# A change to a kernel

A Trainium2 kernel in raw Bass. Each change is traced through the code before it is run; then its result is given, and at the end why.

## The inputs

From the reference program:

~~~python
D_MODEL = 1024
BATCH = 1
SEQ = 256
DEPTH = 1
N_MIXERS = 2
RMS_EPS = 1e-5
SSD_EXPAND = 2
SSD_D_INNER = SSD_EXPAND * D_MODEL
SSD_HEADDIM = 64
SSD_N_HEADS = SSD_D_INNER // SSD_HEADDIM
SSD_N_GROUPS = 4
SSD_HEADS_PER_GROUP = SSD_N_HEADS // SSD_N_GROUPS
SSD_D_STATE = 128
SSD_D_CONV = 4
SSD_CHUNK = 128
SSD_GN = SSD_N_GROUPS * SSD_D_STATE
SSD_CONV_DIM = SSD_D_INNER + 2 * SSD_GN
SSD_IN_DIM = SSD_D_INNER + SSD_CONV_DIM + SSD_N_HEADS
DA_HEAD_DIM = 64
DA_N_HEADS = D_MODEL // (2 * DA_HEAD_DIM)
DA_Q_BLOCK = 128
MEM_LEN = 256
XA_N_HEADS = 4
XA_HEAD_DIM = D_MODEL // XA_N_HEADS
N_EXPERTS = 32
TOP_K = 4
D_FF = D_MODEL
SWIGLU_LIMIT = 7.0
SWIGLU_ALPHA = 1.702
MOE_BLOCK = 256
N_SSD_LAYERS = (DEPTH + N_MIXERS - 1) // N_MIXERS
N_DA_LAYERS = DEPTH // N_MIXERS
kernel_name = 'hybrid_ssd_diffattn_memxattn_moe'
~~~

The reference program's inputs, by name, type and shape:

~~~text
x: float32 [1, 256, 1024]
mem: float32 [1, 256, 1024]
mixer_norm: float32 [1, 1024]
xattn_norm: float32 [1, 1024]
mem_norm: float32 [1, 1024]
ffn_norm: float32 [1, 1024]
ssd_w_in: float32 [1, 1024, 5152]
ssd_conv_w: float32 [1, 4, 3072]
ssd_conv_b: float32 [1, 3072]
ssd_dt_bias: float32 [1, 32]
ssd_a_log: float32 [1, 32]
ssd_d: float32 [1, 32]
ssd_norm: float32 [1, 2048]
ssd_w_out: float32 [1, 2048, 1024]
da_w_qkv: float32 [0, 1024, 3072]
da_lambda_q1: float32 [0, 64]
da_lambda_k1: float32 [0, 64]
da_lambda_q2: float32 [0, 64]
da_lambda_k2: float32 [0, 64]
da_subln: float32 [0, 128]
da_w_o: float32 [0, 1024, 1024]
xa_w_q: float32 [1, 1024, 1024]
xa_w_kv: float32 [1, 1024, 2048]
xa_w_o: float32 [1, 1024, 1024]
moe_w_router: float32 [1, 1024, 32]
moe_b_router: float32 [1, 32]
moe_w_gate_up: float32 [1, 32, 1024, 2048]
moe_b_gate_up: float32 [1, 32, 2048]
moe_w_down: float32 [1, 32, 1024, 1024]
moe_b_down: float32 [1, 32, 1024]
final_norm: float32 [1024]
~~~

## The kernel

This version passes the check below. Parts that the changes do not touch are left out, as marked.

~~~python
from contextlib import ExitStack
import concourse.bass as bass
from concourse import mybir
F32 = mybir.dt.float32
F32R = mybir.dt.float32r
I32 = mybir.dt.int32
U32 = mybir.dt.uint32
ALU = mybir.AluOpType
ACT = mybir.ActivationFunctionType
AX_X = mybir.AxisListType.X
ds = bass.ds
P = 128
SEQ = 256
TC = SEQ // P
D = 1024
# ... lines 16 to 21 left out
NE, TOPK = 32, 4
SLOTS = 64
CHUNKS = SEQ // SLOTS
NCOL = NE * CHUNKS
DUMMY = NCOL
PAIRS = NE // 2
MAX_EXTRA = TOPK * SEQ // (SLOTS + 1)
# ... lines 29 to 31 left out
WP = 4096
EP = 2048
GP, DP = 4, 2
GR = 4
GJ = 2 * GP // GR
# ... lines 37 to 42 stand in the diff
          d_skip, ssd_norm, w_out, xa_w_q, xa_w_kv, xa_w_o, w_router, b_router, w_gate_up, b_gate_up,
          w_down, b_down, final_norm, out):
    with ExitStack() as ctx:
        def sb(name, shape, dt=F32):
            return ctx.enter_context(nc.sbuf_tensor(name, shape, dt))
        def sem(name):
            return ctx.enter_context(nc.semaphore(name))
# ... lines 50 to 58 left out
        def part(base, first, end, r=None, **sizes):
            v = base[:, first:end]
            return v.rearrange(r, **sizes) if r else v
# ... lines 62 to 66 left out
        odd_ring = nc.alloc_sbuf_tensor_at("odd_ring", [P, GP * WP], F32, offset=wring_at + 8 * WP)
# ... lines 68 to 102 left out
        g_ffn = part(sq, 0, D)
# ... lines 104 to 113 left out
        scatT = part(wring, 6144, 6400)
# ... lines 115 to 117 left out
        xn = part(wring, 0, 2048, r="p (t n) -> p t n", t=TC)
        gus = part(wring, 2048, 3072)
        gu = part(wring, 3072, 4096, r="p (a j h s) -> p a j h s", a=2, j=4, h=2)
        yg = part(wring, 2048, 4096, r="p (t n) -> p t n", t=TC)
        ysb = sb("ysb", [P, 512])
        state = ysb
        cst = sb("cst", [P, 4, P])
# ... lines 125 to 130 stand in the diff
        wrt = sb("wrt", [P, KD, NE])
        parT = sb("parT", [P, 168])
        convw_c, convb_c, g_mix, g_xa, g_mem, g_ssd, g_rt = 0, 96, 120, 128, 136, 144, 160
        bguT = sb("bguT", [P, NE * 16])
# ... lines 135 to 138 left out
        nrm = sb("nrm", [P, 6, 2])
        rst = sb("rst", [P, 6, 2])
# ... lines 141 to 152 left out
        mask4 = sb("mask4", [P, TC, NCOL])
        gate = sb("gate", [P, TC, NE])
# ... lines 155 to 158 left out
        nacx = mask4
# ... lines 160 to 164 left out
        col = sb("col", [P, 3])
        cnt = sb("cnt", [P, 3])
        pick = sb("pick", [P, 16])
        lst = sb("lst", [1, 48])
        lst_i = sb("lst_i", [1, 48], I32)
        ps_all = ctx.enter_context(nc.psum_tensor("ps", [P, 8 * 512], F32))
        ps = [ps_all[:, 512 * b:512 * (b + 1)] for b in range(8)]
        sums = ps_all[:, 4 * 512:8 * 512].rearrange("p (t n c) -> p t n c", n=2, t=TC)
        ld_x = [sem(f"ld_x{t}") for t in range(TC)]
        (ld_mem, ld_rows, ld_small, ld_bg, ld_g, ld_bdn, ld_wdt, ld_wrt, cst_step, cst_done) = (
            sem(n) for n in ("ld_mem", "ld_rows", "ld_small", "ld_bg", "ld_g", "ld_bdn", "ld_wdt",
                             "ld_wrt", "cst_step", "cst_done"))
        w_first = sem("w_first")
        w_ready = [sem(f"w_ready{s}") for s in range(3)]
        g_ready = [sem(f"g_ready{s}") for s in range(2 * GP)]
        d_ready = [sem(f"d_ready{s}") for s in range(DP)]
        dl_ready = [sem(f"dl_ready{s}") for s in range(4 * DP)]
        (par_ps, par_sb, std, normed, nt_ps, nt_dve, nt_act, dt_ps, dt_e, dt_s, da_ok, ac_ps,
         u_ps, conv_done, silu_done, z_ps, z_done, xs_ps, xs_done, bt_ps, bt_sb, dec_in, dec_ok) = (
            sem(n) for n in ("par_ps", "par_sb", "std", "normed", "nt_ps", "nt_dve",
# ... lines 185 to 187 left out
        acx_ok, rall_ok, l_ok = sem("acx_ok"), sem("rall_ok"), sem("l_ok")
        (prep_ps, cb_ok, exp_ok, mt_ok, main_ps, st_ok, xde_ok, y_read, u_ok, ssu_ok, kv_ps,
         kv_sb, stdu, un_ok, ut_ps, ut_hi, ut_lo, wo_ps, h_ok) = (
            sem(n) for n in ("prep_ps", "cb_ok", "exp_ok", "mt_ok", "main_ps", "st_ok",
                             "xde_ok", "y_read", "u_ok", "ssu_ok", "kv_ps", "kv_sb", "stdu", "un_ok", "ut_ps",
                             "ut_hi", "ut_lo", "wo_ps", "h_ok"))
        (q_ps, q_sb, sc_ps, nmax, pexp, pn_ok, pT_ps, pT_sb, pv_ps, pv_sb) = (
            sem(n) for n in ("q_ps", "q_sb", "sc_ps", "nmax", "pexp", "pn_ok", "pT_ps", "pT_sb", "pv_ps",
                             "pv_sb"))
        (rt_ps, lmax, rexp, mask_ok, gate_ok, rank_ps, cnt_ps, val_ok, pos_ps, pick_ok, lst_ps, lst_ok) = (
            sem(n) for n in ("rt_ps", "lmax", "rexp", "mask_ok", "gate_ok", "rank_ps", "cnt_ps", "val_ok",
                             "pos_ps", "pick_ok", "lst_ps", "lst_ok"))
        ld_gf, wh_ok, wl_ok, xz_hi, oh_ok = (
            sem(n) for n in ("ld_gf", "wh_ok", "wl_ok", "xz_hi", "oh_ok"))
        tap_ok = sem("tap_ok")
        dtT_ps, dtT_sb = sem("dtT_ps"), sem("dtT_sb")
        wo_half, gu_part = sem("wo_half"), sem("gu_part")
        hT_ps, hT_act, hT_dve, wrt_ok, lgT_ok, lg_ps, mask4_ok, first_ps, lim_ok = (
# ... lines 206 to 211 stand in the diff
        (hot_ok, gath_a, gath_b, xsa_ok, xsb_ok, gu_used, gus_act, gus_dve, t_ps, gate_b, up_b, sg_ok, act_ok, dn_used, y_ok,
         scat_ok, st_ps, sT_ok, fin_ps, stdf, o_ok, ld_out) = (
            sem(n) for n in ("hot_ok", "gath_a", "gath_b", "xsa_ok", "xsb_ok", "gu_used", "gus_act", "gus_dve", "t_ps", "gate_b",
                             "up_b", "sg_ok", "act_ok", "dn_used", "y_ok", "scat_ok", "st_ps", "sT_ok", "fin_ps",
# ... lines 216 to 269 left out
        def u_out(p, b, m):
            return ps[(0, 1, 6, 7)[2 * b + m]][:, 0:SEQ] if p == 0 else ps[2 * (p % 2) + b][:, SEQ * m:SEQ * (m + 1)]
# ... lines 272 to 275 left out
        def gu_slot(n):
            if n < GP:
                return slot(n)
            return part(odd_ring, WP * (n - GP), WP * (n - GP + 1))
        def gu_w(n):
            return gu_slot(n).rearrange("p (k n) -> p k n", k=2)
        def dn_w(s):
            return slot(GP + s).rearrange("p (k n) -> p k n", k=4)
        def dn_last(n):
            return gu_slot(n).rearrange("p (k n) -> p k n", k=4)
        def gu_group(odd, j):
            base = part(odd_ring, 0, GP * WP) if odd else part(ring, 0, GP * WP)
            return base[:, GS * WP * j:GS * WP * (j + 1)].rearrange("p (k n) -> p k n", k=GR)
        gu_rows = w_gate_up.rearrange("e (j p k) n -> e j p k n", p=P, k=GR)
        def gu_dram(e, s, k0, k1):
            return gu_rows[e, s // GS, :, 2 * (s % GS) + k0:2 * (s % GS) + k1, :]
        dn_dram = w_down.rearrange("e (s p k) n -> e s p k n", p=P, k=4)
        def load_gate_up(sp, e, odd, s):
            n = GP * odd + s
            sp.dma_start(gu_w(n), gu_dram(e, s, 0, 2)).then_inc(g_ready[n], 16)
        def load_down(sp, e, s):
            sp.dma_start(dn_w(s), dn_dram[e, s, :, :, :]).then_inc(d_ready[s], 16)
        def load_gate_up_row(sp, e, odd, s, kk):
            n = GP * odd + s
            sp.dma_start(gu_w(n)[:, kk:kk + 1, :], gu_dram(e, s, kk, kk + 1)).then_inc(g_ready[n], 16)
        def load_down_rows(sp, e, s, half):
            rows = slice(2 * half, 2 * half + 2)
# ... lines 303 to 313 stand in the diff
        @block.sync
        def _(sp):
            for t in range(TC):
                sp.dma_start(h[:, t, :], x[P * t:P * (t + 1), :]).then_inc(ld_x[t], 16)
# ... lines 318 to 346 left out
            sp.dma_start(g_ffn, ffn_norm.partition_broadcast(P)).then_inc(ld_g, 16)
# ... lines 348 to 359 left out
            sp.wait_ge(normed, 2 * 3 + TC)
# ... lines 361 to 364 left out
            for a in range(2):
                sp.wait_ge(gu_part, a + 1)
                sp.dma_start(gu_w(0)[:, 0:1, 1024 * a:1024 * (a + 1)],
                             gu_dram(2, 0, 0, 1)[:, :, 1024 * a:1024 * (a + 1)]).then_inc(g_ready[0], 16)
            for s in range(GP):
                if s:
                    sp.wait_ge(gu_part, s + 2)
                    load_gate_up_row(sp, 2, 0, s, 0)
# ... lines 373 to 380 stand in the diff
                for j in groups:
                    sp.wait_ge(gu_used, 2 * GP * i + (GP * (c - 2) + GS * (j + 1)))
                    load_gate_up_group(sp, e, c % 2, j)
            def reload_down(e, i, c):
# ... lines 385 to 406 stand in the diff
                sp.wait_ge(gu_used, GP * (NE - 2) + n + 1)
                for half in range(2):
                    rows = slice(2 * half, 2 * half + 2)
                    sp.dma_start(dn_last(n)[:, rows, :],
                                 dn_dram[NE - 2 + n // DP, n % DP, :, rows, :]).then_inc(dl_ready[2 * n + half], 16)
            sp.wait_ge(lst_ok, 1)
            extra = sp.value_load(lst_i[0:1, 32:33], min_val=0, max_val=MAX_EXTRA)
            with sp.If(extra > 0):
                sp.wait_ge(dn_used, DP * NE)
                with sp.Fori(0, EXTRA_PAIRS, 1) as q:
                    for c in range(2):
                        e = sp.value_load(lst_i[0:1, ds(2 * q + (16 + c), 1)], min_val=0, max_val=NE - 1)
                        reload_gate_up(e, q, NE + c)
                        reload_down(e, q, NE + c)
# ... lines 421 to 427 left out
        def _(pool):
# ... lines 429 to 434 left out
            nc.gpsimd.memset(ident, 0.0)
            settle(nc.gpsimd.memset(cst[:, 1:4, :], 1.0))
            nc.gpsimd.affine_select(out=ident, in_=ident, compare_op=ALU.not_equal, fill=1.0, base=0,
# ... lines 438 to 440 left out
            settle(nc.gpsimd.affine_select(out=stri, in_=stri, compare_op=ALU.is_gt, fill=0.0, base=0,
                                           pattern=[[1, P]], channel_multiplier=-1))
            settle(nc.gpsimd.iota(iota_i[:, :], pattern=[[0, 2], [1, SLOTS]], base=1, channel_multiplier=0))
            for chunk in range(CHUNKS):
                r = slice(NE * chunk, NE * (chunk + 1))
                settle(nc.gpsimd.iota(col_i[r, 0:1], pattern=[[0, 1]], base=NE * chunk - DUMMY, channel_multiplier=1))
                settle(nc.gpsimd.iota(col_i[r, 1:2], pattern=[[0, 1]], base=0, channel_multiplier=1))
                least = SLOTS * chunk if chunk else 2 * SEQ
                settle(nc.gpsimd.iota(col_i[r, 2:3], pattern=[[0, 1]], base=least, channel_multiplier=0))
            nc.gpsimd.tensor_copy(iota[:, :], iota_i[:, :])
            nc.gpsimd.tensor_copy(col[:, :], col_i[:, :]).then_inc(cst_done, 1)
            pool.wait_ge(acx_ok, 1)
            pool.wait_ge(z_ps, 6)
            for c in range(TC):
# ... lines 455 to 460 stand in the diff
            def take(n):
                pe.wait_ge(w_ready[wslot_of(n)], 16 * wloads(n))
                return wpiece(n)
            pe.wait_ge(cst_step, 1)
            for _ in range(WARM):
                mm(ps[0][:, 0:P], ones, ones, start=True, stop=True)
            pe.wait_ge(cst_step, 2)
            def parameters(t):
                pe.wait_ge(ld_rows, 112)
                tr(ps[7][:, 0:120], rows_a[0:120, :], ident[0:120, 0:120])
                tr(ps[7][:, 128:176], rows_b[0:48, :], ident[0:48, 0:48]).then_inc(par_ps, 1)
            def norm_transposes(n, src, bank0=0, filler=None):
                for t in range(TC):
                    pe.wait_ge(normed, 2 * n + t + 1)
                    for b in range(4):
                        for k in (2 * b, 2 * b + 1):
                            at_ = (k % 2) * SEQ + t * P
                            last = tr(ps[bank0 + b][:, at_:at_ + P], src[:, t, k * P:(k + 1) * P], ident)
# ... lines 479 to 486 left out
            def dt_and_biases():
                pe.wait_ge(ld_wdt, 16)
                for half in range(2):
                    for j in range(4):
                        last = mm(ps[4][HEADS * j:HEADS * (j + 1), 0:SEQ], wdt[:, 4 * half + j, :],
# ... lines 492 to 494 left out
                for n in range(4):
                    last = tr(ps[5][:, n * P:(n + 1) * P], bg_rows.rearrange("p (q j) -> p j q", j=4)[:, n, :], ident)
# ... lines 497 to 786 left out
            mm(ps[1][:, 0:NE], stri, mask[:, 0, :], start=True, stop=True)
            mm(ps[1][:, NE:2 * NE], stri, mask[:, 1, :], start=True, stop=False)
            mm(ps[1][:, NE:2 * NE], ones, mask[:, 0, :], start=False, stop=True).then_inc(rank_ps, 1)
            keep_warm(0, 2)
            pe.wait_ge(sums_ok, 1)
            G_BANK, D_BANK = 3, 2
            def first_gather(half, ms):
                for m in ms:
                    k = 4 * (m % 2) + 2 * (m // 2) + half
                    for t in range(TC):
                        last = mm(ps[(D_BANK, G_BANK)[half]][:, P * m:P * (m + 1)], xn[:, t, P * k:P * (k + 1)],
# ... lines 798 to 800 left out
            def gather_half(i, pair, half):
                if half == 0:
                    pe.wait_ge(hot_ok, i + (pair + 1))
                else:
                    pe.wait_ge(xsa_ok, i + (pair + 1))
                for m in range(4):
                    k = 4 * (m % 2) + 2 * (m // 2) + half
                    for t in range(TC):
                        last = mm(ps[G_BANK][:, P * m:P * (m + 1)], xn[:, t, P * k:P * (k + 1)],
                                  onehot[:, t, :, :], start=t == 0, stop=t == TC - 1)
                last.then_inc((gath_a, gath_b)[half], 1)
            def scatter_transpose(i, c):
                pe.wait_ge(scat_ok, 2 * i + c)
                for t in range(TC):
                    last = tr(ps[D_BANK][:, P * t:P * (t + 1)], scat[:, t, :], ident)
                last.then_inc(st_ps, 1)
            def gate_up(i, c, expert, first=False):
                for s in range(GP):
# ... lines 819 to 825 stand in the diff
                        for a in range(2):
                            for half in range(2):
                                c0 = 1024 * a + 512 * half
                                last = mm(ps[a][SLOTS * half:SLOTS * (half + 1), :], xs[:, m, c % 2, :],
                                          w[:, kk, c0:c0 + 512], start=s + kk == 0, stop=s + kk == GP)
                            if first and kk == 0 and (s == 0 or a == 1):
                                last.then_inc(gu_part, 1)
                        if first and s == 1 and kk == 0:
                            first_gather(1, (2, 3))
                    last.then_inc(gu_used, 1)
            def transposes(i, c):
                pe.wait_ge(gus_act, 2 * i + (c + 1))
                pe.wait_ge(gus_dve, 2 * i + (c + 1))
                for a in range(2):
                    for j in range(4):
                        c0 = 512 * a + P * j
                        last = tr(ps[a][:, P * j:P * (j + 1)], gus[:, c0:c0 + P], ident)
                    last.then_inc(t_ps, 1)
            def down(i, c):
                pe.wait_ge(act_ok, 2 * i + (c + 1))
                pe.wait_ge(sT_ok, 2 * i + (c + 1))
                for s in range(DP):
                    pe.wait_ge(d_ready[s], 32 * i + 16 * d_loads(s, c))
                    w = dn_w(s)
                    for kk in range(4):
                        k = 4 * s + kk
                        for half in range(2):
                            last = mm(ps[D_BANK][SLOTS * half:SLOTS * (half + 1), :], act[:, k, :],
                                      w[:, kk, 512 * half:512 * (half + 1)], start=k == 0, stop=k == KD - 1)
                    last.then_inc(dn_used, 1)
            def scatter(i, c, rows=scatT):
                pe.wait_ge(y_ok, 2 * i + (c + 1))
                for t in range(TC):
                    for half in range(2):
                        r = slice(SLOTS * half, SLOTS * (half + 1))
                        last = mm(ps[4 + 2 * t + half][:, :], rows[r, P * t:P * (t + 1)], ysb[r, :], start=False,
                                  stop=True, skip_group_check=True)
                return last
# ... lines 864 to 875 left out
            def last_experts(i):
                scatter_transpose(i, 1)
                pe.wait_ge(gate_b, 2 * i + 1)
                pe.wait_ge(up_b, 2 * i + 1)
                gate_up(i, 1, NE - 1)
                pe.wait_ge(act_ok, 2 * i + 1)
                pe.wait_ge(sT_ok, 2 * i + 1)
                last_down(0, D_BANK, act, (0,))
                transposes(i, 1)
                pe.wait_ge(scat_ok, 2 * i + 2)
                for t in range(TC):
                    last = tr(ps[G_BANK][:, P * t:P * (t + 1)], scat[:, t, :], ident)
                last.then_inc(st_ps, 1)
                last_down(0, D_BANK, act, (1, 2, 3))
                pe.wait_ge(sT_ok, 2 * i + 2)
                pe.wait_ge(act_ok, 2 * i + 2)
                last_down(1, G_BANK, act_last, (0, 1))
# ... lines 893 to 948 stand in the diff
                    gather_half(q, PAIRS, 0)
                    gather_half(q, PAIRS, 1)
                    for c in (NE, NE + 1):
                        pe.wait_ge(gate_b, 2 * q + c)
                        pe.wait_ge(up_b, 2 * q + c)
                        gate_up(q, c, c)
                        transposes(q, c)
                        scatter_transpose(q, c + 1)
                        down(q, c)
                        scatter(q, c)
                tr(ps[0][:, 0:P], ident, ident).then_inc(extra_ps, 1)
        @block.scalar
        def _(act_):
            def fn(out_, in_, func, **kw):
                return nc.scalar.activation(out_, in_, func, **kw)
# ... lines 964 to 967 left out
            def norm_stats(n, src, junk):
                for t in range(TC):
# ... lines 970 to 973 left out
                    fn(junk[:, t, :], src[:, t, :], ACT.Square, accum_out=nrm[:, n, t:t + 1])
                    act_.drain()
                    fn(nrm[:, n, t:t + 1], nrm[:, n, t:t + 1], ACT.Sqrt, bias=eps[:, 0:1],
                       scale=1.0 / D).then_inc(std, 1)
# ... lines 978 to 980 left out
            def first_rows():
                for k in (2, 3, 6, 7):
                    act_.wait_ge(nt_ps, k // 2 + 1)
                    fn(xT[:, k, :], ps[2 + k // 2][:, SEQ * (k % 2):SEQ * (k % 2 + 1)], ACT.Copy,
                       scale=parT[:, g_mix + k:g_mix + k + 1]).then_inc(nt_act, 1)
            def w_hi(n, half):
# ... lines 987 to 992 left out
                fn(hi, raw_, ACT.Copy).then_inc(wh_ok, 1)
# ... lines 994 to 1000 left out
            fn(xz[0], xT[:, :, :], ACT.Copy).then_inc(xz_hi, 1)
# ... lines 1002 to 1054 left out
            fn(btok, ps[7][:, :].rearrange("p (g n) -> p g n", g=GROUPS), ACT.Copy).then_inc(bt_sb, 1)
# ... lines 1056 to 1062 left out
            def state_out(i):
                if i % 2 == 0:
                    act_.wait_ge(main_ps, i + 1)
                    fn(state[:, :], ps[6][:, :], ACT.Copy).then_inc(st_ok, 1)
            def kv_out(i):
                act_.wait_ge(kv_ps, i + 1)
                src = ps[KV_BANK[i]][:, :]
                if i < 4:
                    fn(kT[:, 2 * i:2 * i + 2, :], src.rearrange("p (m s) -> p m s", m=2),
                       ACT.Copy).then_inc(kv_sb, 1)
                else:
                    n = (i - 4) // 2
                    fn(vv[:, i % 2, 512 * n:512 * (n + 1)], src, ACT.Copy).then_inc(kv_sb, 1)
# ... lines 1076 to 1141 left out
            for hd in range(XH):
                act_.wait_ge(pv_ps, hd + 1)
                fn(xo[hd // 2][0][:, 2 * (hd % 2):2 * (hd % 2) + 2, :], ps[hd][:, :].rearrange("p (m s) -> p m s", m=2),
                   ACT.Copy).then_inc(oh_ok, 1)
            w_hi(W_O + 1, 0)
            w_hi(W_O + 1, 1)
            def first_out(half):
                act_.wait_ge((first_ps, gath_b)[half], 1)
                fn(xs[:, 4 * half:4 * half + 4, :, :].rearrange("p m j c -> p (m j c)"), ps[2 + half][:, :],
                   ACT.Copy).then_inc((xsa_ok, xsb_ok)[half], 1)
            def tokens_out(i, pair, half):
                act_.wait_ge((gath_a, gath_b)[half], i + (pair + half))
                fn(xs[:, 4 * half:4 * half + 4, :, :].rearrange("p m j c -> p (m j c)"), ps[3][:, :],
                   ACT.Copy).then_inc((xsa_ok, xsb_ok)[half], 1)
            def scatter_out(i, c):
                act_.wait_ge(st_ps, 2 * i + c)
                fn(scatT[:, :], ps[2][:, 0:SEQ], ACT.Copy).then_inc(sT_ok, 1)
            def gate_out(i, c):
                act_.wait_ge(gu_used, 2 * GP * i + GP * (c + 1))
                fn(gus[:, 0:512].rearrange("p (j q) -> p j q", j=4), ps[0][:, :].rearrange("p (q j) -> p j q", j=4),
                   ACT.Copy).then_inc(gus_act, 1)
# ... lines 1163 to 1165 left out
            def down_out(i, c):
                act_.wait_ge(dn_used, 2 * DP * i + DP * (c + 1))
                fn(ysb[:, :], ps[2][:, :], ACT.Copy).then_inc(y_ok, 1)
            def hT_out(t):
                act_.wait_ge(hT_ps, 2 * t + 1)
                fn(xr[:, 0:4, P * t:P * (t + 1)], ps[2 * t][:, :].rearrange("p (k s) -> p k s", k=4),
                   ACT.Copy).then_inc(hT_act, 1)
            def sum_in(n, t):
                return fn(ps[4 + 2 * t + n][:, :], h[:, t, 512 * n:512 * (n + 1)], ACT.Copy)
# ... lines 1175 to 1178 left out
            fn(xn[:, 1, 0:512], h[:, 1, 0:512], ACT.Square, accum_out=nrm[:, 5, 0:1])
            act_.drain()
            fn(nrm[:, 5, 1:2], nrm[:, 5, 0:1], ACT.Identity, bias=eps[:, 0:1], scale=1.0 / D)
            sum_in(0, 1)
            act_.wait_ge(h_ok, 7)
            fn(xn[:, 0, :], h[:, 0, :], ACT.Square, accum_out=nrm[:, 3, 0:1])
            act_.drain()
            fn(nrm[:, 3, 0:1], nrm[:, 3, 0:1], ACT.Sqrt, bias=eps[:, 0:1], scale=1.0 / D).then_inc(std, 1)
# ... lines 1187 to 1190 left out
            fn(xn[:, 1, 512:1024], h[:, 1, 512:1024], ACT.Square, accum_out=nrm[:, 3, 1:2])
            act_.drain()
            fn(nrm[:, 3, 1:2], nrm[:, 3, 1:2], ACT.Sqrt, bias=nrm[:, 5, 1:2], scale=1.0 / D).then_inc(std, 1)
            sum_in(1, 1).then_inc(sums_ok, 1)
            act_.wait_ge(rt_ps, 1)
            fn(lgT, ps[0][:, 0:SEQ], ACT.Copy).then_inc(lgT_ok, 1)
            act_.wait_ge(lmax, 1)
            for t in range(TC):
                last = fn(gate[:, t, :], lg[:, t, :], ACT.Exp, bias=gsum[:, t, 0:1])
            last.then_inc(rexp, 1)
            first_out(0)
# ... lines 1202 to 1209 stand in the diff
                down_out(i, c - 1)
                sigmoid(i, c)
                if gathers:
                    tokens_out(i, 1, 1)
# ... lines 1214 to 1224 stand in the diff
                act_.wait_ge(dn_used, 2 * DP * i + DP * (c + 1))
                fn(ysb[:, :], ps[bank][:, :], ACT.Copy).then_inc(y_ok, 1)
            scatter_out(PAIRS - 1, 1)
            gate_out(PAIRS - 1, 1)
            act_.wait_ge(st_ps, NE)
            fn(scatT_last[:, :], ps[3][:, 0:SEQ], ACT.Copy).then_inc(sT_ok, 1)
            sigmoid(PAIRS - 1, 1)
            last_down_out(PAIRS - 1, 0, 2)
            last_down_out(PAIRS - 1, 1, 3)
            with act_.If(extra > 0):
                with act_.Fori(0, EXTRA_PAIRS, 1) as q:
                    tokens_out(q, PAIRS, 0)
                    tokens_out(q, PAIRS, 1)
# ... lines 1238 to 1245 left out
            for t in range(TC):
                if t:
                    act_.wait_ge(yg_ok, 1)
                fn(xn[:, t, :].rearrange("p (n c) -> p n c", n=2), sums[:, t, :, :], ACT.Square,
                   accum_out=nrm[:, 4 + t, 0:1]).then_inc(fsum, 1)
                act_.drain()
                fn(rst[:, 4, t:t + 1], nrm[:, 4 + t, 0:1], ACT.Sqrt, bias=eps[:, 0:1],
                   scale=1.0 / D).then_inc(stdf, 1)
            act_.wait_ge(r_ok, 1)
            fn(h[:, 1, 512:1024], yg[:, 1, 512:1024], ACT.Copy, scale=rst[:, 5, 1:2]).then_inc(o_last, 1)
        @block.vector
        def _(dve):
            v = nc.vector
            def norm_chunk(n, t, dst, src, gains=None):
                dve.wait_ge(std, 2 * n + t + 1)
                v.reciprocal(rst[:, n, t:t + 1], nrm[:, n, t:t + 1])
                dve.drain()
                norm_apply(n, t, dst, src, gains)
            def norm_apply(n, t, dst, src, gains):
                if gains is None:
                    v.tensor_scalar(dst[:, t, :], src[:, t, :], rst[:, n, t:t + 1], None,
                                    ALU.mult).then_inc(normed, 1)
                else:
                    v.scalar_tensor_tensor(out=dst[:, t, :].rearrange("q (k p) -> q k p", k=GR),
                                           in0=src[:, t, :].rearrange("q (p k) -> q k p", k=GR), scalar=rst[:, n, t:t + 1],
                                           in1=gains.rearrange("q (p k) -> q k p", k=GR), op0=ALU.mult,
                                           op1=ALU.mult).then_inc(normed, 1)
            def first_rows():
                for k in (0, 1, 4, 5):
                    dve.wait_ge(nt_ps, k // 2 + 1)
                    v.tensor_scalar(xT[:, k, :], ps[2 + k // 2][:, SEQ * (k % 2):SEQ * (k % 2 + 1)],
                                    parT[:, g_mix + k:g_mix + k + 1], None, ALU.mult).then_inc(nt_dve, 1)
# ... lines 1278 to 1318 left out
            v.tensor_copy(dtT, ps[4][:, 0:SEQ]).then_inc(dtT_sb, 1)
# ... lines 1320 to 1381 left out
            def group_row(i):
                g, c = i // 2, i % 2
                v.tensor_scalar(lrow[:, i % 2, :], nacx[:, c, :], ingrp[:, g:g + 1], None, ALU.mult).then_inc(l_ok, 1)
# ... lines 1385 to 1400 left out
            for n in range(8):
# ... lines 1402 to 1411 left out
                v.tensor_tensor(by_head(yb[:, t, cs]), by_head(ps[4 + t][:, :]), spread(small[:, 2, hs]),
                                ALU.mult).then_inc(xs_done, 1)
            w_lo(KV_PIECE[0], 1)
            def decays(i):
                g, c = i // 2, i % 2
                dve.wait_ge(prep_ps, i + 1)
                v.tensor_tensor(cbm[:, i % 2, :], ps[4][:, 0:P], tri, ALU.mult).then_inc(cb_ok, 1)
                if i + 2 < 2 * GROUPS:
                    group_row(i + 2)
            def state_rows(g):
# ... lines 1422 to 1424 left out
                v.tensor_tensor(by_head(xde), by_head(xd[:, 0, gs]), spread(dec[:, 0, hs]),
                                ALU.mult).then_inc(xde_ok, 1)
            def weigh(i):
                dve.wait_ge(exp_ok, i + 1)
                dve.wait_ge(cb_ok, i + 1)
                v.scalar_tensor_tensor(out=mt[:, i % 2, :, :], in0=mt[:, i % 2, :, :], scalar=1.0,
                                       in1=cbm[:, i % 2, :].unsqueeze(1).to_broadcast([P, HPG, P]), op0=ALU.min,
                                       op1=ALU.mult).then_inc(mt_ok, 1)
# ... lines 1433 to 1436 left out
            for i in range(2 * GROUPS):
# ... lines 1438 to 1450 left out
                v.tensor_tensor(yb[:, c, gs], yb[:, c, gs], ps[5][:, :], ALU.add).then_inc(y_read, 1)
# ... lines 1452 to 1455 left out
                v.tensor_tensor(yb[:, c, gs], yb[:, c, gs], zs[:, c, gs], ALU.mult).then_inc(u_ok, 1)
# ... lines 1457 to 1463 left out
            def u_norm(i):
                g, c = i // 2, i % 2
                gs = slice(GW_ * g, GW_ * (g + 1))
                v.tensor_scalar(yb[:, c, gs], yb[:, c, gs], rsu[:, i:i + 1], None, ALU.mult).then_inc(un_ok, 1)
# ... lines 1468 to 1490 left out
            def add_out(first, t, step=1):
                for n in range(2):
                    dve.wait_ge(wo_ps, first + (2 * t + n if step == 1 else t + step * n))
                    r = h[:, t, 512 * n:512 * (n + 1)]
                    v.tensor_tensor(r, r, ps[4 + 2 * n + t][:, :], ALU.add).then_inc(h_ok, 1)
# ... lines 1496 to 1519 left out
            for hd in range(XH):
                dve.wait_ge(pexp, hd + 1)
                v.reciprocal(att[:, 2, 2 * hd:2 * hd + 2], att[:, 1, 2 * hd:2 * hd + 2])
                dve.drain()
                for t in range(TC):
                    n = 2 * hd + t
                    v.tensor_scalar(pr[:, t, hd, :], pr[:, t, hd, :], att[:, 2, n:n + 1], None,
                                    ALU.mult).then_inc(pn_ok, 1)
# ... lines 1528 to 1540 left out
            v.tensor_tensor(wrt[:, :, :], wrt[:, :, :], parT[:, g_rt:g_rt + KD].unsqueeze(2).to_broadcast([P, KD, NE]),
                            ALU.mult).then_inc(wrt_ok, 1)
            v.memset(rank[:, :, NCOL:NCOL + 4], -1.0)
            dve.wait_ge(ld_g, 16)
# ... lines 1545 to 1548 left out
            def add_part(n, t):
                dve.wait_ge(wo_ps, 7 + 2 * n + t)
                r = h[:, t, 512 * n:512 * (n + 1)]
                v.tensor_tensor(r, r, ps[4 + 2 * t + n][:, :], ALU.add).then_inc(h_ok, 1)
            add_part(0, 0)
            add_part(0, 1)
            add_part(1, 0)
            add_part(1, 1)
            hT_out(0)
# ... lines 1558 to 1564 stand in the diff
                v.scalar_tensor_tensor(out=lg[:, t, :], in0=ps[2][:, NE * t:NE * (t + 1)], scalar=rst[:, 3, t:t + 1],
                                       in1=b_rt[:, :], op0=ALU.mult, op1=ALU.add)
            dve.drain()
            for t in range(TC):
                v.max(mx8[:, t, :], lg[:, t, :])
            dve.drain()
            v.tensor_scalar(gsum[:, :, 0], mx8[:, :, 0], -1.0, None, ALU.mult).then_inc(lmax, 1)
            v.memset(mx8[:, :, TOPK:8], 3e38)
            dve.drain()
            for t in range(TC):
# ... lines 1575 to 1582 stand in the diff
            dve.drain()
            v.tensor_tensor(onehot[:, :, :, :], iota[:, 0:SLOTS].unsqueeze(1).unsqueeze(1).to_broadcast([P, TC, 2, SLOTS]),
                            rank[:, :, 0:2].unsqueeze(3).to_broadcast([P, TC, 2, SLOTS]),
                            ALU.is_equal).then_inc(hot_ok, 1)
            dve.drain()
            dve.wait_ge(rexp, 1)
            v.tensor_tensor(gate[:, :, :], gate[:, :, :], mask[:, :, :], ALU.mult)
            dve.drain()
            v.tensor_reduce(gsum[:, :, 1], gate[:, :, :], AX_X, ALU.add)
            dve.drain()
            v.reciprocal(gsum[:, :, 0], gsum[:, :, 1])
# ... lines 1594 to 1599 left out
            def scatter_rows(column, expert):
                for t in range(TC):
                    last = v.tensor_scalar(scat[:, t, :], iota[:, :], rank[:, t, ds(column, 1)],
                                           gate[:, t, ds(expert, 1)], ALU.is_equal, ALU.mult)
                last.then_inc(scat_ok, 1)
            def up_out(i, c):
                dve.wait_ge(gu_used, 2 * GP * i + GP * (c + 1))
                v.tensor_copy(gus[:, 512:1024].rearrange("p (j q) -> p j q", j=4),
                              ps[1][:, :].rearrange("p (q j) -> p j q", j=4)).then_inc(gus_dve, 1)
            def swiglu(i, c, expert, out=act):
                b4 = bguT[:, ds(expert * 16, 16)].rearrange("p (a h j) -> p a j h", a=2, h=2)
                for a in range(2):
                    dve.wait_ge(t_ps, 4 * i + (2 * c + a + 1))
                    v.tensor_tensor(gu[:, a, :, :, :], ps[a][:, :].rearrange("p (j h s) -> p j h s", j=4, h=2),
                                    b4[:, a, :, :].unsqueeze(3).to_broadcast([P, 4, 2, SLOTS]),
                                    ALU.add).then_inc((gate_b, up_b)[a], 1)
# ... lines 1616 to 1619 left out
                v.scalar_tensor_tensor(out=gu[:, 1, :, :, :], in0=gu[:, 1, :, :, :], scalar=1.0,
                                       in1=gu[:, 0, :, :, :], op0=ALU.add, op1=ALU.mult)
                dve.drain()
                dve.wait_ge(sg_ok, 2 * i + (c + 1))
                v.tensor_tensor(out[:, :, :].rearrange("p (h j) s -> p j h s", h=2), gu[:, 1, :, :, :],
                                sg[:, :, :, :], ALU.mult).then_inc(act_ok, 1)
            v.tensor_tensor(gate[:, :, :], gate[:, :, :], gsum[:, :, 0].unsqueeze(2).to_broadcast([P, TC, NE]),
                            ALU.mult).then_inc(gate_ok, 1)
            dve.drain()
            scatter_rows(0, 0)
            for t in range(TC):
                last = v.tensor_copy(mask4[:, t, :].rearrange("p (c e) -> p c e", e=NE),
                                     mask[:, t, :].unsqueeze(1).to_broadcast([P, CHUNKS, NE]))
            last.then_inc(mask4_ok, 1)
            for chunk in range(1, CHUNKS):
                v.tensor_scalar(rank[:, :, NE * chunk:NE * (chunk + 1)], rank[:, :, 0:NE], -1.0 * SLOTS * chunk, None,
# ... lines 1636 to 1642 stand in the diff
                    one_hot(1, 2 * i + 3).then_inc(hot_ok, 1)
# ... lines 1644 to 1670 stand in the diff
            with dve.If(extra > 0):
                with dve.Fori(0, EXTRA_PAIRS, 1) as q:
                    columns = [dve.value_load(lst_i[0:1, ds(2 * q + j, 1)], min_val=0, max_val=DUMMY)
                               for j in range(2)]
                    dve.wait_ge(gath_b, q + PAIRS)
                    one_hot(0, columns[0])
                    one_hot(1, columns[1]).then_inc(hot_ok, 1)
                    for j in range(2):
                        c = NE + j
                        expert = dve.value_load(lst_i[0:1, ds(2 * q + (16 + j), 1)], min_val=0, max_val=NE - 1)
                        dve.wait_ge(st_ps, 2 * q + c)
                        scatter_rows(columns[j], expert)
                        up_out(q, c)
                        swiglu(q, c, expert)
# ... lines 1685 to 1687 left out
            for t in (1, 0):
                if t == 0:
                    dve.wait_ge(fsum, 1)
                v.tensor_tensor(yg[:, t, :].rearrange("p (n c) -> p n c", n=2), sums[:, t, :, :],
                                g_fin.rearrange("p (n c) -> p n c", n=2), ALU.mult).then_inc(yg_ok, 1)
            for t in range(TC):
                dve.wait_ge(stdf, t + 1)
                r = v.reciprocal(rst[:, 5, t:t + 1], rst[:, 4, t:t + 1])
# ... lines 1696 to 1698 left out
                for n in range(2 - t):
                    v.tensor_scalar(h[:, t, 512 * n:512 * (n + 1)], yg[:, t, 512 * n:512 * (n + 1)],
                                    rst[:, 5, t:t + 1], None, ALU.mult).then_inc(o_ok, 1)
# ... lines 1702 to 1721 left out
~~~

## The check

Each version is built for the chip and then run in the instruction-level simulator with its race detector on. The run must end, and the outputs must be finite and agree with the reference within bounds. A version can fail by a data race, a semaphore race, a deadlock, NaN or inf, wrong values, a read of memory that it has not written, or a refusal by the build. The simulator fills memory that was never written with NaN and refuses most reads of bytes that still belong to an earlier tile. The race detector takes semaphore waits and drains, with what follows from them, as order. Queue order serves between TensorE's matmuls and transposes, except in the row-tile case below; on another engine it does not order a compute instruction's write after an earlier compute instruction's read, whatever the distance. It also counts as data races, when nothing orders them, two engines on one PSUM bank and 32-partition quadrant, reads included; two matmuls from different row tiles of one tiling mode into one bank and quadrant; and two Pool instructions in which different Q7 cores both read or both write the same 16 partitions, the cores being counted from each operand's start partition. A wait on an engine's compute instruction covers its earlier compute instructions. Most reads of SBUF or PSUM bytes last written under another tensor's name are refused, padding included.

## Change 1, to the kernel above

~~~diff
--- before.py
+++ after.py
@@ -37,6 +37,8 @@
 GS = GR // 2
 RSLOTS = 8
 MIDDLE = 8
+BY_PIECES = (3, 4, 31)
+AHEAD = ((0, 4), (25, 2), (26, 0))
 HSLOTS = 4
 WARM = 17
 def build(nc, x, mem, mixer_norm, xattn_norm, mem_norm, ffn_norm, w_in, conv_w, conv_b, dt_bias, a_log,
@@ -125,6 +127,7 @@
         ident, tri, stri, ones = (cst[:, n, :] for n in range(4))
         wdt_f, wdt_at = big("wdt", KD * HEADS)
         wdt = part(wdt_f, 0, KD * HEADS, r="p (k h) -> p k h", k=KD)
+        gateT = part(wdt_f, 0, SEQ)
         lrow = nc.alloc_sbuf_tensor_at("lrow", [P, TC, P], F32R, offset=wdt_at)
         by8 = sb("by8", [P, HPG])
         ingrp = sb("ingrp", [P, GROUPS])
@@ -206,6 +209,7 @@
             sem(n) for n in ("hT_ps", "hT_act", "hT_dve", "wrt_ok", "lgT_ok", "lg_ps", "mask4_ok", "first_ps",
                              "lim_ok"))
         wq_ok = sem("wq_ok")
+        rst_ok = sem("rst_ok")
         sums_ok, extra_ps = sem("sums_ok"), sem("extra_ps")
         r_ok, o_last, yg_ok, fsum = sem("r_ok"), sem("o_last"), sem("yg_ok"), sem("fsum")
         hot_first, gT_ps, gT_ok = sem("hot_first"), sem("gT_ps"), sem("gT_ok")
@@ -303,11 +307,16 @@
             sp.dma_start(dn_w(s)[:, rows, :], dn_dram[e, s, :, rows, :]).then_inc(d_ready[s], 16)
         def load_gate_up_group(sp, e, odd, j):
             sp.dma_start(gu_group(odd, j), gu_rows[e, j, :, :, :]).then_inc(g_ready[GP * odd + GS * j], 16)
-        def g_loads(n, c):
-            extra = (0 if n == GP + 1 else 1) if n >= GP else 0 if c < 2 else 1 if n else 2
-            if n % GS == 0:
-                return c // 2 + 1 + extra
-            return min(c // 2, 1) + 1 + extra + (1 if n >= GP and c >= NE - 1 else 0)
+        def transfers(n, e):
+            if e % 2 != n // GP:
+                return 0
+            if e == 1:
+                return 1 if n == GP + 1 else 2
+            if e == 2:
+                return 2 if n else 3
+            return 1 if e == 0 or e in BY_PIECES or n % GS == 0 else 0
+        def g_loads(n, e):
+            return sum(transfers(n, x) for x in range(e + 1))
         def d_loads(s, c):
             return (c + 1 if c < NE else c - 1) + (1 if s == 0 else 0)
         block = ctx.enter_context(nc.Block())
@@ -373,8 +382,8 @@
                 sp.wait_ge(gu_used, s + 1)
                 load_gate_up_row(sp, 2, 0, s, 1)
             sp.dma_start(bdn[0:NE, :], b_down).then_inc(ld_bdn, 16)
-            def reload_pieces(e):
-                for s in range(GP):
+            def reload_pieces(e, pieces_):
+                for s in pieces_:
                     sp.wait_ge(gu_used, GP * (e - 2) + s + 1)
                     load_gate_up(sp, e, e % 2, s)
             def reload_gate_up(e, i, c, groups=range(GJ)):
@@ -385,22 +394,16 @@
                 for s in range(DP):
                     sp.wait_ge(dn_used, 2 * DP * i + (DP * (c - 1) + s + 1))
                     load_down(sp, e, s)
-            reload_pieces(3)
-            reload_down(1, 0, 1)
-            reload_gate_up(4, 0, 4)
-            reload_down(2, 0, 2)
-            with sp.Fori(1, PAIRS - 4, 1) as i:
-                for c in (1, 2):
-                    reload_gate_up(2 * i + (c + 2), i, c + 2)
-                    reload_down(2 * i + c, i, c)
-            reload_gate_up(NE - 5, 0, NE - 5, range(0, GJ // 2))
-            reload_down(NE - 7, 0, NE - 7)
-            reload_gate_up(NE - 5, 0, NE - 5, range(GJ // 2, GJ))
-            for e in range(NE - 6, NE - 3):
-                reload_down(e, 0, e)
-                reload_gate_up(e + 2, 0, e + 2)
-            reload_down(NE - 3, 0, NE - 3)
-            reload_pieces(NE - 1)
+            for c in range(1, NE - 2):
+                e = c + 2
+                ahead = [n for first, n in AHEAD if c >= first][-1]
+                for part_, s0, s1 in ((0, 0, ahead), (1, ahead, GP)):
+                    if part_:
+                        reload_down(c, 0, c)
+                    if e in BY_PIECES:
+                        reload_pieces(e, range(s0, s1))
+                    else:
+                        reload_gate_up(e, 0, e, range(s0 // GS, s1 // GS))
             sp.wait_ge(cnt_ps, 1)
             sp.dma_start(g_fin, final_norm.partition_broadcast(P)).then_inc(ld_gf, 16)
             for n in range(2 * DP):
@@ -455,6 +458,14 @@
                 nc.gpsimd.tensor_tensor(rall[:, c, :, :], by8[:, :].unsqueeze(2).to_broadcast([P, HPG, P]),
                                         acx[:, c, :].unsqueeze(1).to_broadcast([P, HPG, P]),
                                         ALU.mult).then_inc(rall_ok, 1)
+            pool.wait_ge(ld_g, 16)
+            pool.wait_ge(std, 2 * 3 + TC)
+            nc.gpsimd.tensor_tensor(xn[:, 1, :].rearrange("q (k p) -> q k p", k=GR),
+                                    h[:, 1, :].rearrange("q (p k) -> q k p", k=GR),
+                                    g_ffn.rearrange("q (p k) -> q k p", k=GR), ALU.mult)
+            pool.drain()
+            pool.wait_ge(rst_ok, 1)
+            nc.gpsimd.tensor_scalar(xn[:, 1, :], xn[:, 1, :], rst[:, 3, 1:2], None, ALU.mult).then_inc(normed, 1)
         @block.tensor
         def _(pe):
             mm, tr = nc.tensor.matmul, nc.tensor.transpose
@@ -819,7 +830,8 @@
                     if s % 2 == 0:
                         pe.wait_ge((xsa_ok, xsb_ok)[s // 2], i + (c // 2 + 1))
                     n = GP * (c % 2) + s
-                    pe.wait_ge(g_ready[n], 16 * i + 16 * g_loads(n, c) if n % GS == 0 else 16 * g_loads(n, expert))
+                    pe.wait_ge(g_ready[n], 16 * i + 16 * (g_loads(n, expert) - (expert - c) // 2) if n % GS == 0 else
+                               16 * g_loads(n, expert))
                     w = gu_w(n)
                     for kk in range(2):
                         m = 4 * (s // 2) + 2 * kk + s % 2
@@ -893,56 +905,70 @@
                 scatter(i, 0)
                 last_down(1, G_BANK, act_last, (2, 3))
                 scatter(i, 1, scatT_last).then_inc(fin_ps, 1)
-            def regular(i, c, expert, gathers=True):
-                scatter_transpose(i, c)
-                pe.wait_ge(gate_b, 2 * i + c)
-                pe.wait_ge(up_b, 2 * i + c)
-                gate_up(i, c, expert)
-                if gathers:
-                    gather_half(i, 1, 0)
-                down(i, c - 1)
-                transposes(i, c)
-                scatter(i, c - 1)
-                if gathers:
-                    gather_half(i, 1, 1)
-            def biases_and_list():
+            def turn_gate():
                 pe.wait_ge(gate_ok, 1)
+                pe.wait_ge(xsb_ok, MIDDLE + 2)
                 for t in range(TC):
-                    last = tr(ps[D_BANK][0:NE, P * t:P * (t + 1)], gate[:, t, :], ident)
+                    last = tr(ps[G_BANK][0:NE, P * t:P * (t + 1)], gate[:, t, :], ident)
                 last.then_inc(gT_ps, 1)
+            def biases_and_counts():
                 pe.wait_ge(gT_ok, 1)
                 pe.wait_ge(ld_bdn, 16)
                 for n in range(2):
                     for t in range(TC):
-                        mm(ps[4 + 2 * t + n][:, :], scatT[0:NE, P * t:P * (t + 1)],
+                        mm(ps[4 + 2 * t + n][:, :], gateT[0:NE, P * t:P * (t + 1)],
                            bdn[0:NE, 512 * n:512 * (n + 1)], start=False, stop=True, skip_group_check=True)
                 pe.wait_ge(mask4_ok, 1)
                 for t in range(TC):
-                    last = mm(ps[D_BANK][:, 256:257], mask4[:, t, :], ones[:, 0:1], start=t == 0, stop=t == TC - 1)
+                    last = mm(ps[G_BANK][:, 256:257], mask4[:, t, :], ones[:, 0:1], start=t == 0, stop=t == TC - 1)
                 last.then_inc(cnt_ps, 1)
+            def places():
                 pe.wait_ge(val_ok, 1)
-                mm(ps[D_BANK][:, 258:259], stri, cnt[:, 0:1], start=True, stop=True).then_inc(pos_ps, 1)
+                mm(ps[G_BANK][:, 258:259], stri, cnt[:, 0:1], start=True, stop=True).then_inc(pos_ps, 1)
+            def overflow_list():
                 pe.wait_ge(pick_ok, 1)
-                mm(ps[D_BANK][0:1, 272:288], col[:, 0:1], pick[:, :], start=True, stop=True)
-                mm(ps[D_BANK][0:1, 288:304], col[:, 1:2], pick[:, :], start=True, stop=True)
-                mm(ps[D_BANK][0:1, 304:305], cnt[:, 0:1], ones[:, 0:1], start=True, stop=True).then_inc(lst_ps, 1)
-                pe.wait_ge(lst_ok, 1)
+                mm(ps[G_BANK][0:1, 272:288], col[:, 0:1], pick[:, :], start=True, stop=True)
+                mm(ps[G_BANK][0:1, 288:304], col[:, 1:2], pick[:, :], start=True, stop=True)
+                mm(ps[G_BANK][0:1, 304:305], cnt[:, 0:1], ones[:, 0:1], start=True, stop=True).then_inc(lst_ps, 1)
+            def regular(i, c, expert, gathers=True, lists=False):
+                scatter_transpose(i, c)
+                if lists:
+                    turn_gate()
+                pe.wait_ge(gate_b, 2 * i + c)
+                pe.wait_ge(up_b, 2 * i + c)
+                gate_up(i, c, expert)
+                if lists:
+                    biases_and_counts()
+                if gathers:
+                    gather_half(i, 1, 0)
+                down(i, c - 1)
+                if lists:
+                    places()
+                transposes(i, c)
+                scatter(i, c - 1)
+                if lists:
+                    overflow_list()
+                if gathers:
+                    gather_half(i, 1, 1)
             pe.wait_ge(hot_ok, 1)
             pe.wait_ge(normed, 2 * 3 + TC)
             first_gather(0, (0, 1, 2, 3))
             first_gather(1, (0, 1))
             gate_up(0, 0, 0, True)
             transposes(0, 0)
-            regular(0, 1, 1)
-            regular(0, 2, 2, False)
-            with pe.Fori(1, MIDDLE, 1) as i:
-                regular(i, 1, 3)
-                regular(i, 2, 4, False)
-            biases_and_list()
+            for i in range(0, 2):
+                regular(i, 1, 2 * i + 1)
+                regular(i, 2, 2 * i + 2, False)
+            with pe.Fori(2, MIDDLE, 1) as i:
+                regular(i, 1, 5)
+                regular(i, 2, 6, False)
+            regular(MIDDLE, 1, 2 * MIDDLE + 1)
+            regular(MIDDLE, 2, 2 * MIDDLE + 2, False, True)
+            pe.wait_ge(lst_ok, 1)
             extra = pe.value_load(lst_i[0:1, 32:33], min_val=0, max_val=MAX_EXTRA)
-            with pe.Fori(MIDDLE, PAIRS - 1, 1) as i:
-                regular(i, 1, 3)
-                regular(i, 2, 4, False)
+            with pe.Fori(MIDDLE + 1, 15, 1) as i:
+                regular(i, 1, 2 * MIDDLE + 3)
+                regular(i, 2, 2 * MIDDLE + 4, False)
             last_experts(PAIRS - 1)
             with pe.If(extra > 0):
                 with pe.Fori(0, EXTRA_PAIRS, 1) as q:
@@ -1202,8 +1228,11 @@
             first_out(1)
             gate_out(0, 0)
             sigmoid(0, 0)
-            def regular(i, c, gathers=True):
+            def regular(i, c, gathers=True, lists=False):
                 scatter_out(i, c)
+                if lists:
+                    act_.wait_ge(gT_ps, 1)
+                    fn(gateT[0:NE, :], ps[3][0:NE, 0:SEQ], ACT.Copy).then_inc(gT_ok, 1)
                 gate_out(i, c)
                 if gathers:
                     tokens_out(i, 1, 0)
@@ -1214,11 +1243,11 @@
             with act_.Fori(0, MIDDLE, 1) as i:
                 regular(i, 1)
                 regular(i, 2, False)
-            act_.wait_ge(gT_ps, 1)
-            fn(scatT[0:NE, :], ps[2][0:NE, 0:SEQ], ACT.Copy).then_inc(gT_ok, 1)
+            regular(MIDDLE, 1)
+            regular(MIDDLE, 2, False, True)
             act_.wait_ge(lst_ok, 1)
             extra = act_.value_load(lst_i[0:1, 32:33], min_val=0, max_val=MAX_EXTRA)
-            with act_.Fori(MIDDLE, PAIRS - 1, 1) as i:
+            with act_.Fori(MIDDLE + 1, PAIRS - 1, 1) as i:
                 regular(i, 1)
                 regular(i, 2, False)
             def last_down_out(i, c, bank):
@@ -1558,7 +1587,7 @@
             hT_out(1)
             norm_chunk(3, 0, xn, h, g_ffn)
             dve.wait_ge(std, 2 * 3 + TC)
-            v.reciprocal(rst[:, 3, 1:2], nrm[:, 3, 1:2])
+            v.reciprocal(rst[:, 3, 1:2], nrm[:, 3, 1:2]).then_inc(rst_ok, 1)
             dve.drain()
             dve.wait_ge(lg_ps, 1)
             for t in range(TC):
@@ -1575,8 +1604,6 @@
                 v.match_replace(rest[:, t, :], mx8[:, t, :], lg[:, t, :], -3e38)
             dve.drain()
             v.tensor_tensor(mask[:, :, :], rest, lg[:, :, :], ALU.not_equal).then_inc(mask_ok, 1)
-            norm_apply(3, 1, xn, h, g_ffn)
-            dve.drain()
             dve.wait_ge(rank_ps, 1)
             v.scalar_tensor_tensor(out=rank[:, :, 0:NE], in0=ps[1][:, 0:2 * NE].rearrange("p (t n) -> p t n", t=TC),
                                    scalar=1.0, in1=mask[:, :, :], op0=ALU.add, op1=ALU.mult)
@@ -1636,7 +1663,7 @@
                                 ALU.add)
             up_out(0, 0)
             swiglu(0, 0, 0)
-            def regular(i, c, gathers=True, out=act):
+            def regular(i, c, gathers=True, out=act, lists=False):
                 if gathers:
                     dve.wait_ge(gath_b, i + 1)
                     one_hot(0, 2 * i + 2)
@@ -1644,27 +1671,33 @@
                 dve.wait_ge(st_ps, 2 * i + c)
                 scatter_rows(2 * i + c, 2 * i + c)
                 up_out(i, c)
+                if lists:
+                    overflow_places()
                 swiglu(i, c, 2 * i + c, out)
-            def overflow_list():
+                if lists:
+                    overflow_list()
+            def overflow_places():
                 dve.wait_ge(cnt_ps, 1)
-                v.tensor_tensor(cnt[:, 0:1], ps[2][:, 256:257], col[:, 2:3], ALU.is_gt).then_inc(val_ok, 1)
+                v.tensor_tensor(cnt[:, 0:1], ps[3][:, 256:257], col[:, 2:3], ALU.is_gt).then_inc(val_ok, 1)
                 dve.wait_ge(pos_ps, 1)
-                v.tensor_copy(cnt[:, 1:2], ps[2][:, 258:259])
+                v.tensor_copy(cnt[:, 1:2], ps[3][:, 258:259])
                 dve.drain()
                 v.tensor_scalar(pick[:, :], iota0[:, 0:16], cnt[:, 1:2], cnt[:, 0:1], ALU.is_equal,
                                 ALU.mult).then_inc(pick_ok, 1)
+            def overflow_list():
                 dve.wait_ge(lst_ps, 1)
-                v.tensor_scalar(lst[0:1, 0:16], ps[2][0:1, 272:288], float(DUMMY), None, ALU.add)
-                v.tensor_copy(lst[0:1, 16:33], ps[2][0:1, 288:305])
+                v.tensor_scalar(lst[0:1, 0:16], ps[3][0:1, 272:288], float(DUMMY), None, ALU.add)
+                v.tensor_copy(lst[0:1, 16:33], ps[3][0:1, 288:305])
                 dve.drain()
                 v.tensor_copy(lst_i[0:1, 0:33], lst[0:1, 0:33]).then_inc(lst_ok, 1)
             with dve.Fori(0, MIDDLE, 1) as i:
                 regular(i, 1)
                 regular(i, 2, False)
-            overflow_list()
+            regular(MIDDLE, 1)
+            regular(MIDDLE, 2, False, lists=True)
             dve.wait_ge(lst_ok, 1)
             extra = dve.value_load(lst_i[0:1, 32:33], min_val=0, max_val=MAX_EXTRA)
-            with dve.Fori(MIDDLE, PAIRS - 1, 1) as i:
+            with dve.Fori(MIDDLE + 1, PAIRS - 1, 1) as i:
                 regular(i, 1)
                 regular(i, 2, False)
             regular(PAIRS - 1, 1, False, act_last)
~~~

### Trace

1. The diff in order.
   - New constants `BY_PIECES = (3, 4, 31)` and `AHEAD`.
   - `gateT` is a new name for the first 256 columns of `wdt_f`.
   - New semaphore `rst_ok`.
   - `g_loads` becomes a sum of `transfers(n, x)` over experts.
   - The SP reload schedule is a static loop over c = 1..29.
   - Pool computes `xn[:, 1, :]` and posts `normed`.
   - `gate_up` has a new `g_ready` threshold.
   - PE list work moves from bank 2 to bank 3 (`G_BANK`) and into `regular(MIDDLE, 2, ...)`. The loops split at 2, 8 and 9.
   - ACT copies `gateT` from `ps[3]` inside that same step.
   - DVE posts `rst_ok`, loses `norm_apply(3, 1, ...)` and one drain, and has its overflow code split in two, reading `ps[3]`.

2. `g_loads` at the start. Is each count what SP has issued?
   - Expert 0 has 1 transfer per slot.
   - Expert 1 has 2, and 1 for n = 5, as in the old formula (2 and 1).
   - Expert 2: n = 0 gives 1+3 = 4 (old 4), and n = 1..3 give 3 (old 3).
   - Expert 3 comes in pieces: n = 4 → 3, n = 5 → 2, n = 6, 7 → 3, the same as before.
   - Expert 4 is now in pieces: n = 0 → 5, n = 1 → 4, n = 2 → 4, n = 3 → 4. `reload_pieces(e, range(0, 4))` issues exactly one per slot.

3. The threshold is `16 * i + 16 * (g_loads(n, expert) - (expert - c) // 2)` for even n.
   - i=0, expert 1, n=4: 16·2 = 32.
   - i=1, expert 3: 16+16(3−1) = 48, the third transfer. Expert 4, n=0: 16+16(5−1) = 80, the fifth.
   - Loop from 2 with experts 5 and 6: i=2, n=4: 32+16(4−2) = 64 against 4 transfers. n=0: 32+16(6−2) = 96 against 6. i=7, n=4 (expert 15): 112+32 = 144, and transfers are 2+7 = 9.
   - i=8, expert 17: 128+16(10−8) = 160. Expert 18: 128+16(12−8) = 192.
   - Loop 9..14 with 19 and 20: i=9 gives 144+32 = 176 (11) and 144+64 = 208 (13).
   - Expert 31: 240+16(17−15) = 272, which is 17 transfers.
   - Extra pair, c=32, q=0: 16·19 = 304. Through expert 30 there are 18, plus one.

   Odd n: n=1 stays at 4 from expert 4 on, and n=5 at 2 until expert 31 makes it 3. A group transfer posts on its even slot, which PE has waited for before the odd one. The counts match everywhere.

4. The SP order. For c < 25, `ahead` is 4: gate/up of c+2, then down c. At c=25, `range(0, 2)`, down 25, `range(2, 4)`. From 26 on, down comes first. That reproduces the removed order of experts, including 31 by pieces after down 29, with expert 4 now in pieces. The guards: pieces of 4 wait `gu_used` ≥ 8+s+1, so PE is done with expert 2's slot s. Group waits are 4(e−2)+2(j+1). `reload_down(c, 0, c)` waits 2(c−1)+s+1, the old value with i folded in. Could SP starve PE? Piece c+2 needs only `gate_up(c)`, whose weights were issued earlier. No cycle forms.

5. Pool's new work. Does it write `xn[:, 1, :]` too early? ACT used that range as Square junk. Its last such write for this norm precedes the eighth `std`, which Pool awaits, and `sum_in` only reads `h`. ACT had the finished `h` before its squares. `g_ffn` is covered by `ld_g`. Between Pool's two operations stands `pool.drain()`, and both keep to the same partitions, so no Q7 core reads another's output. `rst[:, 3, 1:2]` is covered by `rst_ok`. All operands are SBUF; a per-partition scalar and a multiply are ordinary forms. Value: (h·g)·rst replaces (h·rst)·g, a rounding difference only.

6. Two engines now post `normed`. Can Pool's come before DVE's seventh? DVE issues `norm_chunk(3, 0, ...)` before the reciprocal that posts `rst_ok`, and a wait on an engine's compute instruction covers its earlier compute instructions; so 7 precedes 8. PE's wait for 8 therefore covers both halves of `xn`. SP's wait for 8 guards both readers of `g_ffn`, but no longer covers DVE's mask work. Its next DMA is in lines left out, as are the places of `lgT`, `rest` and others that might share bytes with `xn` or `g_ffn`; no printed line shows an overlap.

7. The removed DVE drain stood between the write of `mask` and the rank operation that reads it. `dve.wait_ge(rank_ps, 1)` follows a PE matmul that consumed `mask` (PE's own `mask_ok` wait is in omitted lines). The RAW is ordered through PE.

8. `gateT`. ACT writes `gateT[0:NE, :]`, all 256 columns, under `wdt_f`, and PE reads the same rows under the same name. `lrow` shares the bytes but its users belong to the SSD phase, long before through waits. `wdt_f` has 8·32 = 256 columns, so it fits. The dtype of `big` is in omitted lines; `lrow`'s separate F32R name suggests that the base is F32.

9. Bank 3 in step (8, 2). Before the transpose, PE waits `xsb_ok` ≥ 10: one from `first_out(1)`, nine from `tokens_out(i, 1, 1)` with i = 0..8, so ACT has finished reading bank 3. `gT_ok` then orders ACT's read before the count matmul at column 256. `val_ok` orders DVE's read before the place matmul. `pick_ok` follows DVE's read of column 258. `lst_ok`, awaited by PE before the gather of step (9, 1), follows the last reads. Each `start=True` clears bits, not data, and every needed value has been read or is kept.

10. Bank 2: `down(8, 1)` writes it after `sT_ok` ≥ 18, which `scatter_out(8, 2)` posts. DVE no longer reads bank 2. Nothing collides there.

11. Deadlock in step (8, 2)?
   - PE: scatter transpose, gate transpose, gate_up, bias, counts, down, places, transposes, scatter, list.
   - ACT: scatter_out, gateT, gate_out, down_out, sigmoid.
   - DVE: scatter_rows, up_out, places, swiglu, list.
   - DVE's `cnt_ps` needs `gT_ok`, which ACT gives before `gate_out`.
   - `down(8, 1)` needs `act_ok` 18, from `swiglu(8, 1)`, already done.
   - PE's `val_ok` needs only DVE past `up_out`. DVE's `pos_ps` comes after down, which does not need DVE's current step.
   - `transposes` has both `gus` counts; `scatter(8, 1)` has `down_out`; `swiglu` has `t_ps` before PE asks for anything later. Then `lst_ps`, then `lst_ok`.

   The chain is acyclic.

12. Bias matmuls use K = 32 rows into banks 4..7 between K = 64 scatters, as they did one step earlier. These are different tiling modes, and no other engine reads those banks then. The bias is added once, before the final sums. `scatT` is no longer overwritten, so scatter rows stay intact.

13. Weighing: no printed line breaks an order, a count or a value. The riskiest new access is Pool's early write of `xn[:, 1, :]`, closed by `pool.wait_ge(std, 2 * 3 + TC)` for the printed users. Next is the reuse of bank 3, closed by `pe.wait_ge(xsb_ok, MIDDLE + 2)` and `lst_ok`. The residual risk is a hidden alias that only the old DVE order protected. The forecast is a pass.

Verdict before the run: it passes the check (chance of passing: 82 in 100).

### Result

The version passed the check. It also gave the right result on a Trainium2 chip.

## Why change 1 passed

A near version failed with a data race:

~~~text
PsumBankConflict: PSUM bank conflict (core 0): Activation READ(ps) and the earlier PE WRITE(ps) both use PSUM bank 3, partitions 0-31, and nothing orders them: the earlier instruction is PE instruction #3071 and engine Activation is only synchronized with PE instructions through #3067.
Prior Instruction I-3445 :  PE Matmult out=[dt.float32@ps_set+1664:[[4096, 32], [1, 128]]] in=[dt.float32@cst_set:[[512, 128], [1, 128]], dt.float32@gate_set+32:[[64, 128], [1, 32]]] start_tensor_calc=True stop_tensor_calc=True is_transpose=True tile_size=(128, 32) tile_position=(0, 0)  update:S[gT_ps]++1
[cut]
~~~

From that version to this one:

~~~diff
--- before.py
+++ after.py
@@ -908,4 +908,5 @@
             def turn_gate():
                 pe.wait_ge(gate_ok, 1)
+                pe.wait_ge(xsb_ok, MIDDLE + 2)
                 for t in range(TC):
                     last = tr(ps[G_BANK][0:NE, P * t:P * (t + 1)], gate[:, t, :], ident)
~~~

The place most likely to break is bank 3, which the gate transposes now share with the token gathers. In `regular(MIDDLE, 1)` ACT ends with `tokens_out(i, 1, 1)`, which reads all of `ps[3]` into `xs`. PE then runs `scatter_transpose(8, 2)`, whose `scat_ok` wait follows only DVE, and writes `ps[G_BANK][0:NE, ...]`. `gate_ok` was met long before.

`pe.wait_ge(xsb_ok, MIDDLE + 2)` closes this. `first_out(1)` gives 1 and `tokens_out` for i = 0..8 gives 9, so 10 means that the last bank 3 copy is done. Without it the next wait for `xsb_ok` ≥ 10 comes in `gate_up` at s = 2, after the transposes.

The near version lacks exactly that line. Its message names the PE transpose at `ps_set+1664`, which is 3·512 + 128, the t = 1 transpose, with ACT synchronised only through #3067. The unnamed ACT read is likely `tokens_out(8, 1, 1)`.

The message gives the rule: two engines on one bank and partitions 0-31 need an order. The Trainium skill's PSUM page makes it a hardware error too; the near version on a chip is not run. The kernel before transposed into bank 2, whose last ACT read was covered by `y_ok` ≥ 16 in `scatter(7, 1)`. Later reuses of bank 3 hang on `gT_ok`, `val_ok`, `pick_ok` and `lst_ok`.

The trace in hindsight. The forecast was right. Step 9 decided it: it counted `xsb_ok` as 1 + 9 = 10 and tied that to ACT having finished with bank 3, which is what the near run shows to be needed. Steps 2 and 3 recount correctly (64 and 96 at i = 2, 192 for expert 18, 272 for expert 31, 304 for c = 32), as do `sT_ok` and `act_ok` at 18. Steps 6, 7 and 8 leaned on left-out lines: aliases of `xn` and `g_ffn`, PE's wait on `mask_ok`, and the dtype of `big`. Step 5 did so for ACT's wait on the finished `h`. The pass settles these doubts for the checked schedule.

To carry over. When a transpose or matmul moves to a PSUM bank that another engine also drains, find that engine's last read before the new write and check that the writer waits for its full count before the write, not in a later call.
